# A change to a kernel

A Trainium2 kernel in raw Bass. Each change is traced through the code before it is run; then its result is given, and at the end why.

## The inputs

From the reference program:

~~~python
D_MODEL = 1024
BATCH = 1
SEQ = 256
DEPTH = 4
N_MIXERS = 3
HEAD_DIM = 64
RMS_EPS = 1e-6
SWA_Q_HEADS = D_MODEL // HEAD_DIM
SWA_KV_HEADS = SWA_Q_HEADS // 4
SWA_WINDOW = 128
ROPE_THETA = 150000.0
GLA_HEADS = 4
GLA_DK = D_MODEL // 2
GLA_DV = D_MODEL
GLA_RANK = 16
GLA_TAU = 16.0
GLA_CHUNK = 64
FOX_HEADS = D_MODEL // HEAD_DIM
FOX_BLOCK = 128
D_FF = -(-8 * D_MODEL // (3 * 256)) * 256
DEPTH_2 = 1
MIX_WIDTH = D_MODEL
WIDTH_A = MIX_WIDTH // 2
WIDTH_B = MIX_WIDTH - WIDTH_A
N_HEADS_A = WIDTH_A // HEAD_DIM
DIFF_V_DIM = 2 * HEAD_DIM
N_HEADS_B = WIDTH_B // DIFF_V_DIM
DILATED_PATTERNS = ((128, 1), (512, 4), (2048, 16))
D_FF_2 = 2816
CONV_WIDTH = 3
NUM_BUCKETS = 32
MAX_DISTANCE = 2048
N_BIAS_HEADS = N_HEADS_A + N_HEADS_B
Q_BLOCK = 128
EPS = 1e-6
NEG = -1e30
PROJ_WIDTH = 3 * WIDTH_A + 2 * N_HEADS_B * 2 * HEAD_DIM + WIDTH_B
_drawn_inputs = setup_inputs
def setup_inputs(seed=0):
    out = dict(first_inputs(seed))
    for name, value in second_inputs(seed + 1).items():
        if name != "x":
            out[name + "_2"] = value
    return out
def setup_inputs(seed=0):
    import zlib
    import numpy as np
    out = dict(_drawn_inputs(seed))
    spreads = {}
    factors = {'swa_sinks': 8.0,
     'gla_b_gate': 5.493,
     'gla_head_norm': 4.97,
     'q_norm_a_2': 8.0,
     'k_norm_a_2': 8.0,
     'q_norm_b_2': 6.807,
     'k_norm_b_2': 6.977,
     'lambda_q1_2': 3.159,
     'lambda_k1_2': 2.955,
     'lambda_q2_2': 16.102,
     'lambda_k2_2': 13.156,
     'conv_b_2': 5.098}
    for name, (base, spread) in spreads.items():
        noise = np.random.default_rng([zlib.crc32(name.encode()), seed]).standard_normal(out[name].shape)
        drawn = base * np.exp(spread * noise) if base else spread * noise
        out[name] = __import__('jax').numpy.asarray(drawn.astype(out[name].dtype))
    for name, factor in factors.items():
        out[name] = (out[name] * factor).astype(out[name].dtype)
    return out
~~~

## The kernel

This version passes the check below. Parts that the changes do not touch are left out, as marked.

~~~python
from contextlib import ExitStack
import math
import numpy as np
import concourse.bass as bass
from concourse import mybir
F32 = mybir.dt.float32
F32R = mybir.dt.float32r
BF16 = mybir.dt.bfloat16
ACT = mybir.ActivationFunctionType
ALU = mybir.AluOpType
AXX = mybir.AxisListType.X
P = 128
D = 1024
S = 256
C = D // P
FF = 2816
STEPS = FF // 256
UC = 256
UNIT = 2048
RAW = 6
CV = 3
ADA_UNITS = 12
EPS = 1e-6
NEG = -1.0e30
HD = 64
DK = 128
TAU = 16.0
SUB = 16
# ... lines 29 to 31 left out
IN_UNITS = {"swa": 6, "gla": 12, "fox": 12, "b2": 12}
OUT_UNITS = 4
FFN_UNITS = 3 * STEPS
# ... lines 35 to 42 left out
PAR_AT, PAR_N = columns([("c", 16), ("ada_b", 48 * 5), ("gain", 8 * 11), ("conv", 16 * STEPS), ("qkn", 4),
                         ("subln", 1), ("bgate", 4), ("hnorm", 2), ("lam", 4), ("sinks", 32), ("bf", 1),
                         ("rel", 12), ("gateup", 512)])
class Plan:
    def __init__(self, kinds):
        self.kinds = kinds
        self.n = len(kinds)
        self.uin, self.uout, self.uffn = [], [], []
        u = 0
# ... lines 52 to 66 stand in the diff
        for on_pool in self.pool_unit:
            p += on_pool
            v += not on_pool
            self.vec_count.append(v)
            self.pool_count.append(p)
        self.norm = []
        n = 0
        self.final_norm = None
        for k in kinds:
            if k == "b2":
                self.final_norm = n
                n += 1
# ... lines 79 to 86 stand in the diff
    if kind == "gla":
        return []
    out = []
# ... lines 90 to 94 left out
def program(nc, weights, ada, x_in, cst_in, par_in, w16_in, onehot_in, scratch, out, kinds=KINDS):
    plan = Plan(kinds)
# ... lines 97 to 99 left out
    with ctx:
        def sb(name, shape, dt=F32):
            return ctx.enter_context(nc.sbuf_tensor(name, shape, dt))
        def sem(name):
            return ctx.enter_context(nc.semaphore(name))
# ... lines 105 to 108 left out
        acc = sb("acc", [P, 2, 512])
        X = sb("X", [P, C, S])
        XN = sb("XN", [P, C, S])
        hhi = sb("hhi", [P, C, S], F32R)
        hlo = sb("hlo", [P, C, S], F32R)
        QT = sb("QT", [P, 8, S])
        KT = sb("KT", [P, 8, S])
        SCR = sb("SCR", [P, 6, 512])
# ... lines 117 to 119 left out
        PAR = sb("PAR", [P, PAR_N])
        w16hi = sb("w16hi", [P, 2, P], F32R)
        w16lo = sb("w16lo", [P, 2, P], F32R)
        RB = sb("RB", [P, 2, S])
        MOD = sb("MOD", [P, 2, 48])
        AFF = sb("AFF", [P, 2, C])
# ... lines 126 to 136 left out
        zeros = sb("zeros", [16, 512], BF16)
        LC = sb("LC", [16, 3, S])
        V = XN[:].rearrange("p c s -> p (c s)").rearrange("p (t n) -> p t n", t=2)
# ... lines 140 to 145 stand in the diff
            return PAR[:, PAR_AT[name] + a:PAR_AT[name] + a + n]
        ident, ones = cst("ident", P), cst("ones", P)
        def two(ap):
            return ap.rearrange("p (a b) -> p a b", a=2)
        def bc(ap, n):
            return ap.unsqueeze(1).to_broadcast([P, n, ap.shape[1]])
        par_in_s, cst_in_s, x_in_s, w16_in_s, oh_in_s = (sem(n) for n in ("par_loaded", "cst_loaded", "x_loaded", "w16_loaded", "onehot_loaded"))
# ... lines 153 to 158 stand in the diff
        ev_act, ev_vec = sem("projection_read_act"), sem("projection_read_vec")
        aux_in, aux_pe, aux_roots, aux_done = sem("aux_squares"), sem("aux_product"), sem("aux_roots"), sem("aux_done")
        small_pe = sem("narrow_projection")
        lc_done = sem("log_forget_ready")
        lc_act = sem("log_forget_act")
        s_ready, s_masked, st_max, att_exp, att_den = (sem(n) for n in ("scores_ready", "scores_masked", "max_ready", "exp_ready", "den_ready"))
        p_norm, p_comb, pt_ready, pt_read, pv_done = (sem(n) for n in ("probs_normalised", "probs_combined", "probs_transposed", "probs_copied", "pv_ready"))
        o_hi, o_lo = sem("out_hi"), sem("out_lo")
        d_sq, d_sum, d_root, d_o = sem("diff_squares"), sem("diff_sums"), sem("diff_roots"), sem("diff_out32")
        sg_done, a32_done, ahi_done, alo_done = sem("silu_gate"), sem("act_product"), sem("act_hi"), sem("act_lo")
        cv_act, cv_vec = sem("conv_centre"), sem("conv_sides")
        g_act, g_vec, g_pe, g_kt = sem("gla_act"), sem("gla_vec"), sem("gla_pe"), sem("gla_keys_copied")
        vec_link, act_link = sem("vec_link"), sem("act_link")
        pro_act, pro_vec, pro_pe = sem("prologue_act"), sem("prologue_vec"), sem("prologue_pe")
        bias_out = [sem(f"bias_stored{i}") for i in range(2)]
        bias_in = [sem(f"bias_loaded{i}") for i in range(2)]
        bias_add = sem("bias_counted")
        out_s = sem("stored")
# ... lines 177 to 358 left out
        def gla_pe(pe, narrow):
# ... lines 360 to 376 left out
            for h in range(4):
                pe.wait_ge(g_vec, gv[f"kf{h}"])
                for c in range(4):
                    for b in range(4):
                        r = 64 * (c % 2)
                        col = P * h + 64 * (c // 2) + SUB * b
# ... lines 383 to 410 left out
        def _(sp):
            def load_unit(u, add=0, more=0):
                s_ = u % RAW
                loop = not isinstance(add, int)
                src = weights[bass.ds(sp.snap(u + more) if loop else u, 1)].rearrange("a p n -> p (a n)")
                if u >= RAW:
                    if plan.pool_unit[u - RAW]:
                        need = plan.pool_count[u - RAW] + 2 * add
                        sp.wait_ge(lo_pool, sp.snap(need) if loop else need)
                    else:
                        need = plan.vec_count[u - RAW] + 4 * add
                        sp.wait_ge(lo_vec, sp.snap(need) if loop else need)
# ... lines 423 to 431 stand in the diff
                        sp.wait_ge(ada_acc, sp.snap(need) if loop else need)
                    if loop:
# ... lines 434 to 456 stand in the diff
                        if i == 3:
                            load_ada(ADA_UNITS * l + 11)
                f = plan.uffn[l]
                for u in range(9 if l == 0 else plan.uout[l], f):
# ... lines 461 to 466 stand in the diff
                    sp.wait_ge(g_vec, len(GV))
                with sp.Fori(0, 5) as i:
                    for st in range(2):
                        for j in range(3):
                            load_unit(f + 2 + 3 * st + j, add=i, more=6 * i)
# ... lines 472 to 477 left out
            sp.wait_ge(x_ready, 8 * plan.norms)
            sp.dma_start(out, X[:]).then_inc(out_s, 16)
            sp.wait_ge(out_s, 16)
        @block.gpsimd
        def _(pool):
            def lo(u, add=0):
                if not plan.pool_unit[u]:
                    return
                pool.wait_ge(hi_done, u + 1 + 6 * add)
                pool.tensor_tensor(wlo[:, u % CV, :], raw[:, u % RAW, :], whi[:, u % CV, :].bitcast(F32), ALU.subtract).then_inc(lo_pool, 1)
# ... lines 488 to 496 left out
            for l, kind in enumerate(kinds):
                for i in range(IN_UNITS[kind]):
                    lo(plan.uin[l] + i + 2)
                if kind == "b2":
                    def bias_load(g):
# ... lines 502 to 510 left out
                        for qt in range(2):
                            src = bass.AP(tensor=scratch.tensor, offset=h0 * P * 512 + P - 1 + P * (1 - qt),
                                          ap=[[511, P], [P * 512, nh], [1, S]])
                            dst = adar[:, g % 2, :].rearrange("p (h t s) -> p h t s", h=4, t=2)[:, 0:nh, qt, :]
# ... lines 515 to 553 left out
        def _(act):
# ... lines 555 to 559 left out
            def hi(u, add=0):
                act.wait_ge(raw_in[u % RAW], 16 * (u // RAW + 1) + 16 * add)
                if u >= CV:
                    act.wait_ge(pe_unit, u - CV + 1 + 6 * add)
                act.activation(whi[:, u % CV, :], raw[:, u % RAW, :], ACT.Copy).then_inc(hi_done, 1)
            def softmax_set():
                act.preload_act_table_set("natural_log_exp_and_others")
# ... lines 567 to 573 stand in the diff
                    else:
                        act.wait_ge(x_ready, 8 * (n - 1) + 2 * q + 2)
                    act.activation(XN[:, 2 * q:2 * q + 2, :], X[:, 2 * q:2 * q + 2, :], ACT.Square).then_inc(norm_sq, 1)
# ... lines 577 to 586 stand in the diff
            act.activation(w16hi[:].rearrange("p a b -> p (a b)"), SCR[:, 4, 0:2 * P], ACT.Copy).then_inc(pro_act, 1)
            softmax_set()
            if has_b2:
                for h in range(12):
# ... lines 591 to 593 left out
                    act.activation(SCR[:, h % 2, :], bank[h % 2][:], ACT.Copy).then_inc(pro_act, 1)
# ... lines 595 to 600 left out
            hi(1)
            for l, kind in enumerate(kinds):
# ... lines 603 to 609 stand in the diff
                    a = aux0[l] + aux.index(i)
                    if a >= 2:
                        act.wait_ge(aux_done, a - 1)
                    act.wait_ge(pe_unit, u0 + i + 1)
                    src = bank[IB[i % 4]][:]
                    act.activation(SCR[:, a % 2, :], src, ACT.Copy if kind == "swa" else ACT.Square).then_inc(aux_in if kind == "b2" else ev_act, 1)
# ... lines 616 to 621 left out
                for i in range(IN_UNITS[kind]):
# ... lines 623 to 625 left out
                    else:
                        act.wait_ge(pe_unit, u0 + i + 1)
                        src = bank[IB[i % 4]][:]
                        if kind == "swa":
                            dst, fn, sc = V[:, :, 0:UC], ACT.Copy, 1.0
                        elif kind == "b2":
                            dst, fn, sc = V[:, :, UC * {4: 0, 5: 1, 10: 2, 11: 3}[i]:][:, :, 0:UC], ACT.Copy, 1.0
                        elif kind == "gla":
                            if i < 4:
                                dst, fn, sc = QT[:, 2 * i:2 * i + 2, :], ACT.Copy, float(DK) ** -0.5 if i < 2 else 1.0
                            elif i < 8:
                                dst, fn, sc = V[:, :, UC * (i - 4):UC * (i - 3)], ACT.Copy, 1.0
                            else:
                                dst, fn, sc = KT[:, 2 * (i - 8):2 * (i - 8) + 2, :], ACT.Silu, 1.0
                        else:
                            if i < 8:
                                dst, fn, sc = (QT if i < 4 else KT)[:, 2 * (i % 4):2 * (i % 4) + 2, :], ACT.Copy, 1.0
                            else:
                                dst, fn, sc = V[:, :, UC * (i - 8):UC * (i - 7)], ACT.Copy, 1.0
# ... lines 645 to 659 left out
                for it in range(n + 5):
# ... lines 661 to 672 left out
                    if 0 <= j < n:
# ... lines 674 to 679 left out
                        act.activation(pt[J % 2][:, 0:w], bank[4 + J % 2][:, 0:w], ACT.Copy).then_inc(pt_read, 1)
                    j = it - 3
                    if 0 <= j < n and j % 2 == 1:
                        g, qt, nk, diff = jobs[l][j]
                        if not diff:
                            act.wait_ge(pv_done, j0 + j + 1)
                            act.activation(hhi[:, g, :], bank[6 + g % 2][:, 0:S], ACT.Copy).then_inc(o_hi, 1)
                        else:
# ... lines 688 to 691 left out
                            root(RB[:, 0, :], RB[:, 1, :], bank[6 + g % 2][:, S:2 * S], P, epsd).then_inc(d_root, 1)
                            act.wait_ge(d_o, k + 1)
# ... lines 694 to 700 stand in the diff
                    if kind == "b2":
                        for h in range(2):
                            act.wait_ge(pe_unit, (f if s_ == 0 else f + 2 + 3 * (s_ - 1)) + h + 1 + 6 * add)
                            if not (first and s_ == 0):
                                act.wait_ge(a32_done, STEPS * l + s_ + 2 * add)
                            for t in range(2):
                                w = PAR_AT["conv"] + 16 * s_ + 8 * h + 4 * t
                                dst = SCR[:, h, 256 * t:256 * t + 256]
# ... lines 709 to 712 left out
                        src = SCR[:, 0, :]
                    else:
                        act.wait_ge(pe_unit, (f if s_ == 0 else f + 2 + 3 * (s_ - 1)) + 1 + 6 * add)
                        if not (first and s_ == 0):
                            act.wait_ge(a32_done, STEPS * l + s_ + 2 * add)
                        src = bank[0][:]
                    act.activation(SCR[:, 2, :], src, ACT.Silu).then_inc(sg_done, 1)
# ... lines 720 to 737 left out
        def _(v):
# ... lines 739 to 743 left out
            def lo(u, add=0):
                if plan.pool_unit[u]:
                    return
                v.wait_ge(hi_done, u + 1 + 6 * add)
                v.tensor_tensor(wlo[:, u % CV, :], raw[:, u % RAW, :], whi[:, u % CV, :].bitcast(F32), ALU.subtract).then_inc(lo_vec, 1)
            def ada_sum(a, h, par_, blk, first=False):
                v.wait_ge(ada_in[h], 16 * a + 16)
                dst = acc[:, par_, :]
                for k in range(4):
                    w = adar[:, h, 512 * k:512 * k + 512]
                    cc = CC[:, 8 * blk + 4 * h + k:8 * blk + 4 * h + k + 1]
                    if h == 0 and k == 0:
                        if not first:
                            v.wait_ge(ada_t, a - 1)
                        v.tensor_scalar(dst, w, cc, None, ALU.mult).then_inc(ada_acc, 1)
# ... lines 759 to 808 stand in the diff
            v.wait_ge(cst_in_s, 16)
            link(v.tensor_scalar(nsink[:], par("sinks", 32), -1.0, None, ALU.mult))
            link(v.tensor_scalar(sublns[:], par("subln", 1), 1.0 - LAMBDA_INIT, None, ALU.mult))
            lq = par("lam", 4).rearrange("p (a b) -> p a b", b=2)
            v.tensor_tensor(lam[:, 0:2], lq[:, :, 0], lq[:, :, 1], ALU.mult).then_inc(pro_vec, 1)
# ... lines 814 to 825 stand in the diff
                link(v.tensor_scalar(lam[:, 5:6], lam[:, 4:5], -LAMBDA_INIT, None, ALU.add))
                link(v.tensor_scalar(lam[:, 4:5], lam[:, 5:6], -1.0, 1.0, ALU.mult, ALU.max))
                link(v.tensor_tensor(lam[:, 4:5], lam[:, 4:5], lam[:, 5:6], ALU.max))
                link(v.reciprocal(lam[:, 6:7], lam[:, 4:5]))
                link(v.tensor_tensor(lam[:, 7:8], lam[:, 6:7], lam[:, 5:6], ALU.mult))
                link(v.tensor_scalar(epsd[:], lam[:, 6:7], lam[:, 6:7], EPS, ALU.mult, ALU.mult))
                link(v.tensor_scalar(epsd[:], epsd[:], 1e-36, None, ALU.max))
            for l, kind in enumerate(kinds):
                if kind == "b2":
                    norm(plan.final_norm)
                if l == 0:
                    v.wait_ge(x_in_s, 16)
                affine(l, 0)
                norm(plan.norm[l], l, 0)
                u0 = plan.uin[l]
                aux = aux_units.get(kind, [])
                def aux_read(i):
                    k = aux.index(i)
                    a = aux0[l] + k
                    if kind == "swa":
# ... lines 846 to 853 left out
                        else:
                            for kv in range(4):
                                src = slice(64 * (kv % 2), 64 * (kv % 2) + 64)
# ... lines 857 to 861 left out
                    else:
                        v.wait_ge(aux_roots, a - aux0[l] + 1)
                        dst = QT if i in (0, 1, 6, 7) else KT
                        t0 = {0: 0, 1: 2, 2: 0, 3: 2, 6: 4, 7: 6, 8: 4, 9: 6}[i]
                        gcol = (0 if i in (0, 1) else 1 if i in (2, 3) else 2 if i in (6, 7) else 3)
                        v.scalar_tensor_tensor(out=dst[:, t0:t0 + 2, :].rearrange("p a b -> p (a b)"), in0=bank[IB[i % 4]][:], scalar=par("qkn", 1, gcol),
                                               in1=SCR[:, 3 + a % 2, :], op0=ALU.mult, op1=ALU.mult).then_inc(aux_done, 1)
# ... lines 869 to 883 stand in the diff
                        ada_read(ADA_UNITS * l + 11)
                    if i - 1 in aux:
                        aux_read(i - 1)
                if kind == "fox":
                    v.wait_ge(small_pe, 1)
                    v.tensor_scalar(LC[:, 0, :], bank[2][0:16, 0:S], par("bf", 1)[0:16], None, ALU.add).then_inc(lc_done, 1)
                    v.wait_ge(lc_act, 1)
                    link(v.scalar_tensor_tensor(out=LC[:, 0, :], in0=LC[:, 0, :], scalar=0.0, in1=LC[:, 1, :], op0=ALU.min, op1=ALU.subtract))
                    link(v.tensor_tensor_scan(LC[:, 1, :], ones[0:16, 0:1].to_broadcast([16, S]), LC[:, 0, :], 0.0, ALU.mult, ALU.add))
                    v.tensor_scalar(LC[:, 2, :], LC[:, 1, :], -8.0, None, ALU.mult)
                    v.tensor_scalar(LC[:, 0, :], LC[:, 1, :], 8.0, None, ALU.mult).then_inc(lc_done, 1)
                if kind == "gla":
                    gla_vec(v)
# ... lines 897 to 902 stand in the diff
                        v.wait_ge(s_ready, J + 1)
                        if it >= 3:
# ... lines 905 to 919 left out
                        v.scalar_tensor_tensor(out=t, in0=PS[:, 2 * (J % 2):2 * (J % 2) + 2, 0:nk], scalar=HD ** -0.5, in1=mask,
                                               op0=ALU.mult, op1=ALU.add).then_inc(s_masked, 1)
# ... lines 922 to 932 left out
                    if 0 <= j < n:
# ... lines 934 to 941 left out
                        else:
# ... lines 943 to 946 left out
                            v.scalar_tensor_tensor(out=t[:, 0, :], in0=t[:, 1, :], scalar=rd[:, 1:2], in1=t[:, 0, :], op0=ALU.mult, op1=ALU.add).then_inc(p_comb, 1)
                            v.wait_ge(p_comb, comb_of[l, j])
                    j = it - 3
                    if 0 <= j < n and j % 2 == 1:
                        g, qt, nk, diff = jobs[l][j]
                        o = 8 * l + g
                        if not diff:
                            v.wait_ge(o_hi, o + 1)
                            v.tensor_tensor(hlo[:, g, :], bank[6 + g % 2][:, 0:S], hhi[:, g, :].bitcast(F32), ALU.subtract).then_inc(o_lo, 1)
                        else:
                            k = g - 4
                            v.wait_ge(d_root, k + 1)
                            if k:
                                v.wait_ge(o_lo, o)
                            v.scalar_tensor_tensor(out=SCR[:, 5, S:2 * S], in0=bank[6 + g % 2][:, 0:S], scalar=sublns[:, 0:1], in1=RB[:, 1, :],
                                                   op0=ALU.mult, op1=ALU.mult).then_inc(d_o, 1)
# ... lines 963 to 974 stand in the diff
                                               op0=ALU.mult, op1=ALU.add).then_inc(x_ready, 1)
                affine(l, 1)
                norm(plan.norm[l] + 1, l, 1)
                f = plan.uffn[l]
                more = l + 1 < L
                a0 = ADA_UNITS * (l + 1)
                def ffn_act(s_, add=0):
                    if kind == "b2":
                        for h in range(2):
# ... lines 984 to 987 left out
                            for tap in range(2):
                                for t in range(2):
                                    w = PAR_AT["conv"] + 16 * s_ + 8 * h + 4 * t + (0 if tap == 0 else 2) + 32 * add
                                    src = b[:, t, 0:S - 1] if tap == 0 else b[:, t, 1:S]
                                    dst = d[:, t, 1:S] if tap == 0 else d[:, t, 0:S - 1]
# ... lines 993 to 1001 left out
                    if not (isinstance(add, int) and s_ == 0):
                        v.wait_ge(alo_done, STEPS * l + s_ + 2 * add)
                    v.tensor_tensor(SCR[:, 3, :], val, SCR[:, 2, :], ALU.mult).then_inc(a32_done, 1)
# ... lines 1005 to 1010 left out
                with v.Fori(0, 5) as i:
                    for st in range(2):
# ... lines 1013 to 1016 left out
                        if more:
                            ada_sum(a0 + 1 + st + 2 * i, 1, (a0 + 1 + st) % 2, blk_of(l + 1))
                        ffn_act(1 + st, add=i)
                        lo(f + 6 + 3 * st, add=i)
                        if more:
                            ada_reduce(a0 + st + 2 * i, (l + 1) % 2, 4 * st + 8 * i, 48 * (l + 1) + 4 * st + 8 * i)
# ... lines 1023 to 1030 stand in the diff
        def _(pe):
            def split_product(o, w, h, first, last):
                for n_, (a, b) in enumerate(((0, 0), (0, 1), (1, 0))):
                    m = pe.matmul(o, w(a), h(b), start=first and n_ == 0, stop=last and n_ == 2, skip_group_check=True)
                return m
            def unit_ready(u, add=0):
                wait_split(pe, u, 4 * add, 2 * add)
# ... lines 1038 to 1050 stand in the diff
                                m = pe.matmul(o, hs[x][:, c, P * t:P * t + P], wt(a), start=(c == 0 and n_ == 0), stop=(c == C - 1 and n_ == 2))
# ... lines 1052 to 1057 stand in the diff
                        pe.wait_ge(norm_sq, 4 * n + c // 2 + 1)
                    m = pe.matmul(bank[3][:, 0:S], ones, XN[:, c, :], start=(c == 0), stop=(c == C - 1))
# ... lines 1060 to 1087 stand in the diff
                sum_squares(plan.norm[l])
                u0 = plan.uin[l]
                aux = aux_units.get(kind, [])
# ... lines 1091 to 1102 left out
                token = {"swa": (5,), "gla": (4, 5, 6, 7), "fox": (8, 9, 10, 11), "b2": (4, 5, 10, 11)}[kind]
                before = norm_parts(plan.split_norm(plan.norm[l]))
                for i in range(IN_UNITS[kind]):
                    if i >= 4:
                        s_, n_ = reads[l, i - 4]
                        if s_ is ev_vec:
# ... lines 1109 to 1126 stand in the diff
                ea, ev = reads_end[l]
                pe.wait_ge(ev_act, ea)
# ... lines 1129 to 1135 stand in the diff
                if kind == "gla":
                    gla_pe(pe, narrow)
                n = len(jobs[l])
                j0 = job0[l]
                for it in range(n + 5):
                    if it < n:
# ... lines 1142 to 1156 left out
                    if 0 <= j < n:
# ... lines 1158 to 1166 left out
                        for h in range(1 if diff else 2):
                            for kt in range(nk // P):
                                m = pe.transpose(bank[4 + J % 2][:, nk * h + P * kt:nk * h + P * kt + P], t[:, h, P * kt:P * kt + P], ident)
                        m.then_inc(pt_ready, 1)
                    j = it - 3
                    if 0 <= j < n:
                        J = j0 + j
                        g, qt, nk, diff = jobs[l][j]
                        pe.wait_ge(pt_read, J + 1)
                        if g >= 2 and qt == 0:
                            pe.wait_ge(o_lo, 8 * l + g - 1)
                        pt = SCR[:, 3 + J % 2, :]
                        for h in range(1 if diff else 2):
                            if diff:
                                o, col, w = bank[6 + g % 2][:, P * qt:P * qt + P], 512 + P * (g - 4), P
                            else:
                                o, w = bank[6 + g % 2][64 * h:64 * h + 64, P * qt:P * qt + P], HD
                                col = HD * (g // 2 if kind == "swa" else 2 * g + h)
                            for kt in range(nk // P):
                                m = pe.matmul(o, V[:, kt, col:col + w], pt[:, nk * h + P * kt:nk * h + P * kt + P], start=(kt == 0), stop=(kt == nk // P - 1))
                        m.then_inc(pv_done, 1)
# ... lines 1188 to 1205 stand in the diff
                    if kind == "b2":
                        pe.wait_ge(cv_vec, 8 * (s_ - 1) + 4 * b + 4 + 16 * add)
                    else:
                        pe.wait_ge(sg_done if b == 0 else a32_done, STEPS * l + s_ + 2 * add)
                def down(u, s_, add=0):
                    unit_ready(u, add)
                    pe.wait_ge(alo_done, STEPS * l + s_ + 1 + 2 * add)
                    for c in range(C):
                        o = bank[4 + c // 2][:, S * (c % 2):S * (c % 2) + S]
# ... lines 1215 to 1223 stand in the diff
                    for st in range(2):
                        bank_free(1 + st, 0, i)
                        half(f + 2 + 3 * st, 0, i)
                        bank_free(1 + st, 1, i)
                        half(f + 3 + 3 * st, 1, i)
# ... lines 1229 to 1265 left out
def pack(i, kinds, source):
# ... lines 1267 to 1270 left out
    units, ada, ada_b, gains = [], [], [], []
    for kind, src in zip(kinds, source):
# ... lines 1273 to 1296 left out
    par = np.zeros((P, PAR_N), np.float32)
# ... lines 1298 to 1321 left out
def build(nc, shapes, kinds=KINDS):
    aps = {k: nc.dram_tensor(k, shape, F32, kind="ExternalInput").ap() for k, shape in shapes.items()}
    scratch = nc.dram_tensor("bias_rows", (12, P, 512), F32, kind="Internal").ap()
# ... lines 1325 to 1335 left out
~~~

## The check

Each version is built for the chip and then run in the instruction-level simulator with its race detector on. The run must end, and the outputs must be finite and agree with the reference within bounds. A version can fail by a data race, a semaphore race, a deadlock, NaN or inf, wrong values, a read of memory that it has not written, or a refusal by the build. The simulator fills memory that was never written with NaN and refuses most reads of bytes that still belong to an earlier tile.

## Change 1, to the kernel above

~~~diff
--- before.py
+++ after.py
@@ -52,15 +52,15 @@
         self.pool_unit = []
         for k in kinds:
             self.uin.append(u)
-            self.pool_unit += [i % 3 == 0 for i in range(IN_UNITS[k])]
+            self.pool_unit += [i % 3 == 1 for i in range(IN_UNITS[k])]
             u += IN_UNITS[k]
             self.uout.append(u)
             self.pool_unit += [False, True, False, False]
             u += OUT_UNITS
             self.uffn.append(u)
-            self.pool_unit += [i % 3 == 0 for i in range(FFN_UNITS)]
+            self.pool_unit += [i % 3 == 1 for i in range(FFN_UNITS)]
             u += FFN_UNITS
-        self.pool_unit.append(True)
+        self.pool_unit.append(False)
         self.units = u + 1
         self.vec_count, self.pool_count = [], []
         v = p = 0
@@ -79,8 +79,6 @@
             self.norm.append(n)
             n += 2
         self.norms = n
-    def h_count(self, n):
-        return 12 * n - (8 if self.final_norm is not None and n > self.final_norm else 0)
     def split_norm(self, n):
         return n - (self.final_norm is not None and n > self.final_norm)
 def attention_jobs(kind):
@@ -140,6 +138,8 @@
         PS = ctx.enter_context(nc.psum_tensor("PS", [P, 8, 512], F32))
         bank = [PS[:, i, :] for i in range(8)]
         IB = [0, 1, 4, 5]
+        ada_sums = PS[:, 2, 0:4]
+        ada_sums0 = PS[:, 7, 256:260]
         def cst(name, n, a=0):
             return CST[:, CST_AT[name] + a:CST_AT[name] + a + n]
         def par(name, n, a=0):
@@ -153,6 +153,7 @@
         raw_in = [sem(f"raw_loaded{i}") for i in range(RAW)]
         ada_in = [sem(f"ada_loaded{i}") for i in range(2)]
         hi_done, lo_vec, lo_pool, pe_unit = sem("hi_split"), sem("lo_split_vec"), sem("lo_split_pool"), sem("unit_multiplied")
+        y_done = sem("down_bank_done")
         ada_acc, ada_t, ada_mod = sem("ada_accumulated"), sem("ada_transposed"), sem("ada_reduced")
         norm_sq, norm_sum, norm_r, norm_h, norm_hi, norm_lo = (sem(n) for n in ("norm_squares", "norm_sums", "norm_roots", "norm_h32", "norm_hi", "norm_lo"))
         x_ready, aff_s = sem("x_updated"), sem("norm_affine")
@@ -423,9 +424,9 @@
                 if loop:
                     sp.nop()
                 sp.dma_start(raw[:, s_, :], src).then_inc(raw_in[s_], 16)
-            def load_ada(a):
+            def load_ada(a, chunks=(0, 1)):
                 loop = not isinstance(a, int)
-                for h in range(2):
+                for h in chunks:
                     src = ada[bass.ds(sp.snap(2 * a + h) if loop else 2 * a + h, 1)].rearrange("a p n -> p (a n)")
                     if loop or a:
                         need = 8 * (a - 1) + 4 * (h + 1)
@@ -434,23 +435,23 @@
                         sp.nop()
                     sp.dma_start(adar[:, h, :], src).then_inc(ada_in[h], 16)
             sp.dma_start(PAR[:], par_in).then_inc(par_in_s, 16)
+            sp.dma_start(SCR[0:32, 5, :], onehot_in).then_inc(oh_in_s, 16)
             load_ada(0)
-            sp.dma_start(X[:], x_in).then_inc(x_in_s, 16)
             sp.dma_start(CST[:], cst_in).then_inc(cst_in_s, 16)
             sp.dma_start(SCR[:, 4, 0:2 * P], w16_in).then_inc(w16_in_s, 16)
-            sp.dma_start(SCR[0:32, 5, :], onehot_in).then_inc(oh_in_s, 16)
             load_ada(1)
+            sp.dma_start(X[:], x_in).then_inc(x_in_s, 16)
             load_ada(2)
+            load_unit(0)
+            load_unit(1)
             load_ada(3)
+            load_unit(2)
             for l, kind in enumerate(kinds):
                 if l == 0:
-                    for i in range(3):
-                        load_unit(i)
                     for i in range(6):
-                        load_ada(4 + i)
+                        if i < 4:
+                            load_ada(4 + i // 2, (i % 2,))
                         load_unit(i + 3)
-                    load_ada(10)
-                    load_ada(11)
                 else:
                     for i in range(IN_UNITS[kind]):
                         load_unit(plan.uin[l] + i)
@@ -461,6 +462,9 @@
                     load_unit(u)
                 load_unit(f)
                 load_unit(f + 1)
+                if l == 0:
+                    for a in range(6, ADA_UNITS):
+                        load_ada(a)
                 more = l + 1 < L
                 a0 = ADA_UNITS * (l + 1)
                 if kind == "gla":
@@ -567,7 +571,7 @@
             def root(dst_log, dst, src, width, eps=epsb):
                 link(act.activation(dst_log, src, ACT.Ln, scale=1.0 / width, bias=eps[:]))
                 return act.activation(dst, dst_log, ACT.Exp, scale=-0.5)
-            def norm(n):
+            def norm(n, l=None, which=0):
                 for q in range(4):
                     if n == 0:
                         act.wait_ge(x_in_s, 16)
@@ -577,10 +581,9 @@
                 act.wait_ge(norm_sum, n + 1)
                 root(RB[:, 0, :], RB[:, 1, :], bank[3][:, 0:S], D).then_inc(norm_r, 1)
                 if n != plan.final_norm:
-                    m = plan.split_norm(n)
-                    for q in range(4):
-                        act.wait_ge(norm_h, plan.h_count(n) + 3 * q + 3)
-                        act.activation(hhi[:, 2 * q:2 * q + 2, :], XN[:, 2 * q:2 * q + 2, :], ACT.Copy).then_inc(norm_hi, 1)
+                    for k in range(C):
+                        act.wait_ge(norm_h, C * plan.split_norm(n) + k + 1)
+                        act.activation(hhi[:, k, :], XN[:, k, :], ACT.Identity, bias=MOD[:, l % 2, 24 * which + k:24 * which + k + 1]).then_inc(norm_hi, 1)
             act.wait_ge(par_in_s, 16)
             act.activation(CC[:], par("c", 16), ACT.Silu).then_inc(pro_act, 1)
             act.wait_ge(w16_in_s, 16)
@@ -603,7 +606,7 @@
                 softmax_set()
                 if kind == "b2":
                     norm(plan.final_norm)
-                norm(plan.norm[l])
+                norm(plan.norm[l], l, 0)
                 u0 = plan.uin[l]
                 aux = aux_units.get(kind, [])
                 def aux_copy(i):
@@ -694,7 +697,7 @@
                             act.activation(hhi[:, g, :], SCR[:, 5, S:2 * S], ACT.Copy).then_inc(o_hi, 1)
                 for i in range(OUT_UNITS):
                     hi(plan.uout[l] + i + 2)
-                norm(plan.norm[l] + 1)
+                norm(plan.norm[l] + 1, l, 1)
                 f = plan.uffn[l]
                 def ffn_gate(s_, add=0):
                     first = isinstance(add, int)
@@ -759,50 +762,42 @@
                     else:
                         v.wait_ge(ada_acc, 8 * a + 4 * h + k)
                         v.scalar_tensor_tensor(out=dst, in0=w, scalar=cc, in1=dst, op0=ALU.mult, op1=ALU.add).then_inc(ada_acc, 1)
-            def ada_reduce(a, lp, col, bias_col):
+            def ada_reduce(a, lp, col, bias_col, src=ada_sums):
                 v.wait_ge(ada_t, a + 1)
-                m = MOD[:, lp, bass.ds(col, 4)]
-                v.tensor_reduce(m, bank[2][:].rearrange("p (a b) -> p a b", b=P), AXX, ALU.add).then_inc(ada_mod, 1)
-                v.wait_ge(ada_mod, 2 * a + 1)
-                v.tensor_tensor(m, m, PAR[:, bass.ds(PAR_AT["ada_b"] + bias_col, 4)], ALU.add).then_inc(ada_mod, 1)
+                v.tensor_tensor(MOD[:, lp, bass.ds(col, 4)], src, PAR[:, bass.ds(PAR_AT["ada_b"] + bias_col, 4)], ALU.add).then_inc(ada_mod, 1)
             def blk_of(l):
                 return 1 if kinds[l] == "b2" else 0
             def ada_all(a):
                 l = a // ADA_UNITS
                 for h in range(2):
                     ada_sum(a, h, a % 2, blk_of(l), first=a < 2)
-            def ada_read(a):
+            def ada_read(a, src=ada_sums):
                 l, j = divmod(a, ADA_UNITS)
-                ada_reduce(a, l % 2, 4 * j, 48 * l + 4 * j)
+                ada_reduce(a, l % 2, 4 * j, 48 * l + 4 * j, src)
             def affine(l, which):
-                v.wait_ge(ada_mod, 2 * (ADA_UNITS * l + (3 if which == 0 else 9)) + 2)
+                v.wait_ge(ada_mod, ADA_UNITS * l + (3 if which == 0 else 9) + 1)
                 sc = MOD[:, l % 2, 8 + 24 * which:16 + 24 * which]
                 v.scalar_tensor_tensor(out=AFF[:, which, :], in0=sc, scalar=1.0, in1=par("gain", 8, 8 * plan.norm[l] + 8 * which),
                                        op0=ALU.add, op1=ALU.mult).then_inc(aff_s, 1)
                 v.wait_ge(aff_s, 2 * l + which + 1)
             def norm(n, l=None, which=0):
                 v.wait_ge(norm_r, n + 1)
-                c = plan.h_count(n)
-                def lows(q):
-                    m = plan.split_norm(n)
-                    v.wait_ge(norm_hi, 4 * m + q + 1)
-                    v.tensor_tensor(hlo[:, 2 * q:2 * q + 2, :], XN[:, 2 * q:2 * q + 2, :], hhi[:, 2 * q:2 * q + 2, :].bitcast(F32), ALU.subtract).then_inc(norm_lo, 1)
-                for q in range(4):
-                    s_ = slice(2 * q, 2 * q + 2)
-                    v.tensor_tensor(XN[:, s_, :], X[:, s_, :], bc(RB[:, 1, :], 2), ALU.mult).then_inc(norm_h, 1)
-                    c += 1
-                    v.wait_ge(norm_h, c)
-                    for k in (2 * q, 2 * q + 1):
-                        if l is None:
-                            v.tensor_scalar(X[:, k, :], XN[:, k, :], par("gain", 1, 8 * n + k), None, ALU.mult).then_inc(x_ready, 1)
-                        else:
-                            v.tensor_scalar(XN[:, k, :], XN[:, k, :], AFF[:, which, k:k + 1], MOD[:, l % 2, 24 * which + k:24 * which + k + 1],
-                                            ALU.mult, ALU.add).then_inc(norm_h, 1)
-                            c += 1
-                    if l is not None and q >= 1:
-                        lows(q - 1)
+                def low(k):
+                    v.wait_ge(norm_hi, C * plan.split_norm(n) + k + 1)
+                    v.scalar_tensor_tensor(out=hlo[:, k, :], in0=XN[:, k, :], scalar=MOD[:, l % 2, 24 * which + k:24 * which + k + 1],
+                                           in1=hhi[:, k, :].bitcast(F32), op0=ALU.add, op1=ALU.subtract).then_inc(norm_lo, 1)
+                for k in range(C):
+                    if l is None:
+                        v.scalar_tensor_tensor(out=X[:, k, :], in0=X[:, k, :], scalar=par("gain", 1, 8 * n + k), in1=RB[:, 1, :],
+                                               op0=ALU.mult, op1=ALU.mult).then_inc(x_ready, 1)
+                    else:
+                        v.scalar_tensor_tensor(out=XN[:, k, :], in0=X[:, k, :], scalar=AFF[:, which, k:k + 1], in1=RB[:, 1, :],
+                                               op0=ALU.mult, op1=ALU.mult).then_inc(norm_h, 1)
+                        if k >= 2:
+                            low(k - 2)
                 if l is not None:
-                    lows(3)
+                    low(C - 2)
+                    low(C - 1)
             link(v.memset(zeros[:], 0.0))
             v.memset(epsb[:], EPS).then_inc(pro_vec, 1)
             v.wait_ge(par_in_s, 16)
@@ -814,12 +809,13 @@
             v.wait_ge(pro_act, 2)
             v.tensor_tensor(w16lo[:].rearrange("p a b -> p (a b)"), SCR[:, 4, 0:2 * P], w16hi[:].rearrange("p a b -> p (a b)").bitcast(F32), ALU.subtract).then_inc(pro_vec, 1)
             for a in range(4):
+                if a == 3:
+                    lo(0)
+                    lo(1)
                 ada_all(a)
                 if a >= 1:
                     ada_read(a - 1)
             ada_read(3)
-            lo(0)
-            lo(1)
             if has_b2:
                 v.wait_ge(pro_act, 15)
                 link(v.tensor_tensor(lam[:, 4:5], lam[:, 3:4], lam[:, 2:3], ALU.subtract))
@@ -869,15 +865,10 @@
                         v.wait_ge(aux_done, a + 1)
                 for i in range(IN_UNITS[kind]):
                     lo(u0 + i + 2)
-                    if l == 0 and i < 6:
-                        ada_all(4 + i)
-                        if i >= 1:
-                            ada_read(4 + i - 1)
-                    if l == 0 and i == 5:
-                        for a in (10, 11):
-                            ada_read(a - 1)
-                            ada_all(a)
-                        ada_read(11)
+                    if l == 0 and i < 4:
+                        ada_sum(4 + i // 2, i % 2, (i // 2) % 2, blk_of(l))
+                    if l == 0 and i in (3, 5):
+                        ada_read(4 + i // 4)
                     if l > 0 and i == 2:
                         ada_all(ADA_UNITS * l + 11)
                     if l > 0 and i == 4:
@@ -897,6 +888,8 @@
                 n = len(jobs[l])
                 j0 = job0[l]
                 for it in range(n + 5):
+                    if l == 0 and it >= 4 and it % 2 == 0 and 6 + it // 2 - 2 < ADA_UNITS:
+                        ada_read(6 + it // 2 - 2, ada_sums0)
                     if it < n:
                         J = j0 + it
                         g, qt, nk, diff = jobs[l][it]
@@ -963,12 +956,14 @@
                             v.wait_ge(d_o, k + 1)
                             v.wait_ge(o_hi, o + 1)
                             v.tensor_tensor(hlo[:, g, :], SCR[:, 5, S:2 * S], hhi[:, g, :].bitcast(F32), ALU.subtract).then_inc(o_lo, 1)
+                    if l == 0 and it < 2 * (ADA_UNITS - 6):
+                        ada_sum(6 + it // 2, it % 2, (it // 2) % 2, blk_of(l))
                 xb = 8 * plan.norm[l]
                 for i in range(OUT_UNITS):
                     lo(plan.uout[l] + i + 2)
                     v.wait_ge(pe_unit, plan.uout[l] + i + 1)
                     if i == 0:
-                        v.wait_ge(ada_mod, 2 * (ADA_UNITS * l + 5) + 2)
+                        v.wait_ge(ada_mod, ADA_UNITS * l + 5 + 1)
                     for t in range(2):
                         k = 2 * i + t
                         v.scalar_tensor_tensor(out=X[:, k, :], in0=bank[IB[i]][:, S * t:S * t + S], scalar=MOD[:, l % 2, 16 + k:17 + k], in1=X[:, k, :],
@@ -1023,8 +1018,11 @@
                 if more:
                     lo(plan.uin[l + 1] + 1)
                     ada_read(a0 + 10)
-                v.wait_ge(pe_unit, f + FFN_UNITS)
                 for k in range(8):
+                    if k < 6:
+                        v.wait_ge(y_done, 3 * l + k // 2 + 1)
+                    else:
+                        v.wait_ge(pe_unit, f + FFN_UNITS)
                     v.scalar_tensor_tensor(out=X[:, k, :], in0=bank[4 + k // 2][:, S * (k % 2):S * (k % 2) + S], scalar=MOD[:, l % 2, 40 + k:41 + k],
                                            in1=X[:, k, :], op0=ALU.mult, op1=ALU.add).then_inc(x_ready, 1)
         @block.tensor
@@ -1038,13 +1036,11 @@
             hs = (hhi, hlo)
             ws = (whi, wlo)
             acts = (ahi, alo)
-            def project(u, b, token_major=False, before=None):
+            def project(u, b, token_major=False):
                 unit_ready(u)
                 for t in range(2):
                     o = bank[b][:, S * t:S * t + S]
                     for c in range(C):
-                        if before and t == 0:
-                            before(c)
                         wt = lambda a: ws[a][:, u % CV, UC * c:UC * c + UC]
                         if token_major:
                             for n_, (a, x) in enumerate(((0, 0), (0, 1), (1, 0))):
@@ -1052,6 +1048,19 @@
                         else:
                             m = split_product(o, lambda a: wt(a)[:, P * t:P * t + P], lambda x: hs[x][:, c, :], c == 0, c == C - 1)
                 m.then_inc(pe_unit, 1)
+            def project_pair(u, before):
+                for b in range(2):
+                    pe.matmul(bank[b][:], zeros[:, 0:P], zeros[:], start=True, stop=True)
+                unit_ready(u)
+                unit_ready(u + 1)
+                for c in range(C):
+                    before(c)
+                    for b in range(2):
+                        for t in range(2):
+                            m = split_product(bank[b][:, S * t:S * t + S], lambda a: ws[a][:, (u + b) % CV, UC * c + P * t:UC * c + P * t + P],
+                                              lambda x: hs[x][:, c, :], False, c == C - 1)
+                        if c == C - 1:
+                            m.then_inc(pe_unit, 1)
             def sum_squares(n):
                 for c in range(C):
                     if c % 2 == 0:
@@ -1060,28 +1069,31 @@
                 m.then_inc(norm_sum, 1)
             def norm_parts(m):
                 def before(c):
-                    if c % 2 == 0:
-                        pe.wait_ge(norm_lo, 4 * m + c // 2 + 1)
+                    pe.wait_ge(norm_lo, C * m + c + 1)
                 return before
-            def ada_turn(a, par_, first=False):
+            def ada_turn(a, par_, first=False, dst=ada_sums):
                 pe.wait_ge(ada_acc, 8 * a + 8)
                 if not first:
-                    pe.wait_ge(ada_mod, 2 * a)
+                    pe.wait_ge(ada_mod, a)
                 for k in range(4):
-                    m = pe.transpose(bank[2][:, P * k:P * k + P], acc[:, par_, P * k:P * k + P], ident)
+                    m = pe.matmul(dst[:, k:k + 1], acc[:, par_, P * k:P * k + P], ones[:, 0:1], start=True, stop=True)
                 m.then_inc(ada_t, 1)
             pe.wait_ge(cst_in_s, 16)
             if has_b2:
                 pe.wait_ge(oh_in_s, 16)
                 pe.wait_ge(par_in_s, 16)
                 for h in range(12):
+                    if h and h % 3 == 0:
+                        ada_turn(h // 3 - 1, (h // 3 - 1) % 2, first=h == 3)
                     if h >= 2:
                         pe.wait_ge(pro_act, 2 + h - 1)
                     pe.matmul(bank[h % 2][:], par("rel", 1, h)[0:32].to_broadcast([32, P]), SCR[0:32, 5, :], start=True, stop=True).then_inc(pro_pe, 1)
                 pe.wait_ge(pro_vec, 2)
                 pe.matmul(bank[7][:, 0:2], ones, lam[:, 0:2], start=True, stop=True).then_inc(pro_pe, 1)
-            for a in range(4):
-                ada_turn(a, a % 2, first=a == 0)
+                ada_turn(3, 1)
+            else:
+                for a in range(4):
+                    ada_turn(a, a % 2, first=a == 0)
             for l, kind in enumerate(kinds):
                 if kind == "b2":
                     sum_squares(plan.final_norm)
@@ -1109,18 +1121,18 @@
                             pe.wait_ge(aux_done, aux0[l] + aux.index(i - 4) + 1)
                         else:
                             pe.wait_ge(s_, n_)
-                    project(u0 + i, IB[i % 4], i in token, before if i == 0 else None)
+                    if i == 0:
+                        project_pair(u0, before)
+                    elif i > 1:
+                        project(u0 + i, IB[i % 4], i in token)
                     if i - 1 in aux:
                         aux_product(i - 1)
-                    if l == 0 and i < 6:
-                        ada_turn(4 + i, i % 2)
-                    if l == 0 and i == 5:
-                        ada_turn(10, 0)
-                        ada_turn(11, 1)
+                    if l == 0 and i in (2, 4):
+                        ada_turn(4 + i // 4, i // 4)
                     if l > 0 and i == 3:
                         ada_turn(ADA_UNITS * l + 11, 1)
                 def narrow(w):
-                    pe.wait_ge(ada_mod, 2 * (ADA_UNITS * l + 12))
+                    pe.wait_ge(ada_mod, ADA_UNITS * (l + 1))
                     for c in range(C):
                         m = split_product(bank[2][0:16, 0:S], lambda a: (w16hi, w16lo)[a][:, w, 16 * c:16 * c + 16], lambda x: hs[x][:, c, :], c == 0, c == C - 1)
                     return m
@@ -1129,7 +1141,7 @@
                 if aux:
                     pe.wait_ge(aux_done, aux0[l] + len(aux))
                 if jobs[l]:
-                    pe.wait_ge(ada_mod, 2 * ADA_UNITS * (l + 1))
+                    pe.wait_ge(ada_mod, ADA_UNITS * (l + 1) if l else 6)
                 if kind == "fox":
                     narrow(1).then_inc(small_pe, 1)
                     pe.wait_ge(lc_done, 2)
@@ -1188,18 +1200,19 @@
                         if diff and qt == 1:
                             pe.wait_ge(d_sq, g - 4 + 1)
                             pe.matmul(bank[6 + g % 2][:, S:2 * S], ones, SCR[:, 5, 0:S], start=True, stop=True).then_inc(d_sum, 1)
-                for i in range(OUT_UNITS):
-                    project(plan.uout[l] + i, IB[i], False, (lambda c: pe.wait_ge(o_lo, 8 * l + c + 1)) if i == 0 else None)
+                    if l == 0 and it >= 3 and it % 2 == 1 and 6 + (it - 3) // 2 < ADA_UNITS:
+                        ada_turn(6 + (it - 3) // 2, ((it - 3) // 2) % 2, dst=ada_sums0)
+                project_pair(plan.uout[l], lambda c: pe.wait_ge(o_lo, 8 * l + c + 1))
+                for i in range(2, OUT_UNITS):
+                    project(plan.uout[l] + i, IB[i])
                 sum_squares(plan.norm[l] + 1)
                 f = plan.uffn[l]
                 before = norm_parts(plan.split_norm(plan.norm[l] + 1))
-                def half(u, b, add=0, before=None):
+                def half(u, b, add):
                     unit_ready(u, add)
                     for t in range(2):
                         o = bank[b][:, S * t:S * t + S]
                         for c in range(C):
-                            if before and t == 0:
-                                before(c)
                             m = split_product(o, lambda a: ws[a][:, u % CV, UC * c + P * t:UC * c + P * t + P], lambda x: hs[x][:, c, :], c == 0, c == C - 1)
                     m.then_inc(pe_unit, 1)
                 def bank_free(s_, b, add):
@@ -1215,9 +1228,10 @@
                         for t in range(2):
                             m = split_product(o, lambda a: ws[a][:, u % CV, D * t + P * c:D * t + P * c + P],
                                               lambda x: acts[x][:, s_ % 2, S * t:S * t + S], False, True)
+                        if s_ == STEPS - 1 and c % 2 and c < C - 1:
+                            m.then_inc(y_done, 1)
                     m.then_inc(pe_unit, 1)
-                half(f, 0, before=before)
-                half(f + 1, 1)
+                project_pair(f, before)
                 for b in range(4, 8):
                     pe.matmul(bank[b][:], zeros[:, 0:P], zeros[:], start=True, stop=True)
                 with pe.Fori(0, 5) as i:
~~~

### Trace

1. The diff, in order.
- Plan: `pool_unit` takes `i % 3 == 1`; the padding unit becomes False; `h_count` goes.
- Names: `ada_sums` is bank 2 columns 0:4, `ada_sums0` is bank 7 columns 256:260; `y_done` is new.
- sp: `load_ada` takes chunks; prologue loads are reordered; ada 6..11 load after `load_unit(f + 1)`.
- ACT norm: eight Identity steps with a MOD bias.
- DVE: `ada_reduce` is one add and one `ada_mod`; `norm` fuses gain and root; sums 6..11 enter layer 0's attention; the last X update waits on `y_done`.
- PE: `project_pair` zeroes banks 0 and 1 and interleaves two units; `ada_turn` is four one-column matmuls; turns move into the rel loop and the attention.

2. Does the unit split stay consistent over the FFN loop? A body handles six units, two with index 1 mod 3, so pool gains 2 and vec 4, matching `2 * add` and `4 * add`. In the last trip (i = 4), `lo(f + 6 + 3 * st)` with st = 1 is f+9+24 = f+33, the next layer's unit 0. The flag consulted is that of f+9, index 9 of the FFN, False; unit 0 of any layer is False, and the padding unit is False too. The three agree. Pool's own calls are partly left out.

3. Does the new `ada_turn` compute the old number? `acc[:, par_, P*k:P*k+P]` is stationary with K=128, M=128, and `ones[:, 0:1]` moves, so row m of column k is the sum of acc column 128k+m over partitions. That equals transpose then reduce. The four start flags clear bits, not data, as the Trainium skill's PSUM page states, and each column is a finished group. DVE reads one PSUM and one SBUF input, which is legal.

4. Do the prologue counts deadlock? PE at h=3, 6, 9 runs turns 0, 1, 2; turn 2 needs `ada_acc` 24 and `ada_mod` 2. DVE at a=2 finishes sum 2, then `ada_read(1)` gives `ada_mod` 2. Only then does a=3 call `lo(0)`, which waits for ACT's `hi(0)`, after the twelve copies that PE can now feed. Unit 0 is loaded after `load_ada(2)`, which needs only sums of 1. No cycle appears. The 12 rel copies and their banks 0/1 are separate from bank 2.

5. Layer 0's projections: DVE sums a=4 at i=0,1 and a=5 at i=2,3; PE turns 4 at i=2 and 5 at i=4; DVE reads 4 at i=3 and 5 at i=5. Turn 5 needs `ada_mod` 5, reached by read 4. The job gate is 6, which is reads 0..5. The counts close.

6. Attention of layer 0: sums at it=0..11 make a=6..11; turns at PE it=3,5,..,13; reads at DVE it=4,6,..,14. Middle trip: turn 8 at it=7 needs `ada_acc` 72, complete after DVE it=5, and `ada_mod` 8, from read 7 at DVE it=6. The last is turn 11 at it=13 and read 11 at it=14. `affine(0,1)` waits for 10 and the output update for 6. sp can load these: unit f+1 replaces a unit six earlier, whose lo part DVE finished during the projections. `acc` parity is guarded by `ada_t >= a - 1`.

7. Does bank 7 collide? With the usual g, qt order of jobs, group 1 is read by ACT and DVE at it=6, columns 0:256, while turn 8 on PE at it=7 writes 256:260. The PSUM page says any same-bank, same-quadrant access by two engines collides, even at different columns. The printed `o_lo` guard before job 4's PV asks only for group 0. PE at it=7 also transposes an earlier job after its normalisation; whether that normalisation follows the `hlo` read on DVE lies in lines 922 to 941, left out. Bytes do not overlap. This stays open.

8. Same bank, other direction: read 8 opens DVE it=8; PE's next bank 7 write is PV job 6 at it=9, after transposes whose probabilities wait for DVE's work after that read if they lag by two jobs. That offset is also in left-out lines. Start bits cleared by a turn hurt no PV sum, since each PV group ends within its block.

9. `project_pair`: zeros has K=16, written by the first linked memset, and PE waits `pro_vec` 2 behind it. For input and FFN pairs `sum_squares` precedes, so X is updated and earlier reads of banks 0/1 are over. For the output pair of an attention layer, the last transposes follow the score reads. After GLA the zeros no longer wait on `o_lo`; which banks GLA reads last is left out. `pe_unit` rises once for bank 0 and once for bank 1, in unit order, and CV=3 holds two live units.

10. Norm: hhi is XN plus shift, rounded; hlo is (XN + shift) - hhi, both eight counts per split norm, matching `C * m + c + 1`. The shift is written before `affine` passes its `ada_mod` 4 (or 10). Writing XN follows `norm_r`, behind PE's reads of the squares. The final norm writes X in place after its squares were read.

11. `y_done` rises at c=1,3,5 of the last step, three a layer, once banks 4, 5, 6 are complete; k=6,7 wait for the unit. DVE then reads banks that PE has left.

12. Weighing: values, counts and cycles close on the printed lines. The riskiest new access is turn 8 into bank 7 beside group 1's readout; its closing order would come through the transposes' wait on the probabilities, in left-out lines. The zeros after GLA come second. Neither is shown to fail, so the forecast leans narrowly to a pass, with a bank race as the alternative.

Verdict before the run: it passes the check (chance of passing: 56 in 100).

### Result

The version failed with a data race.

~~~text
PsumBankConflict: PSUM bank conflict (core 0): DVE READ(PS) and the earlier PE WRITE(PS) both use PSUM bank 7, partitions 0-31, and nothing orders them: the earlier instruction is PE instruction #386 and engine DVE is only synchronized with PE instructions through #380.
Prior Instruction I-6428 :  PE Matmult out=[dt.float32@PS_set+3712:[[4096, 64], [1, 128]]] in=[dt.float32@SCR_set+2176:[[3072, 128], [1, 128]], dt.float32@XN_set+1024:[[2048, 128], [1, 64]]] start_tensor_calc=False stop_tensor_calc=True tile_size=(128, 64) tile_position=(0, 0) 
Current Instruction I-3441 : DVE TensorTensor wait:S[ada_transposed]>=8 out=[dt.float32@MOD_set+28:[[96, 128], [1, 4]]] in=[dt.float32@PS_set+3840:[[4096, 128], [1, 4]], dt.float32@PAR_set+44:[[1092, 128], [1, 4]]] op=AluOpType.add  update:S[ada_reduced]++1
~~~

## Trying a fix

The DVE read waits for `ada_transposed` 8 and writes MOD+28 = 4*7: read 7, at DVE it=6. Its operand PS+3840 is bank 7, column 256 (`ada_sums0`). The PE write at 3712 is bank 7, column 128, 64 wide: job 3's PV (group 1, qt 1), at PE it=6. Turn 7 ends PE it=5, and nothing holds that PV until read 7 is done. The new `dst=ada_sums0` shares the bank; disjoint columns do not help. The odd-group PVs of jobs 2 to 11 are to wait for `ada_mod`: turns before job j there number (j+1)//2, so 6+(j+1)//2. The reverse slip is at turns 8 and 10 (it=7, 11): no printed wait covers groups 1 and 3, so they wait for `o_lo` 2 and 4. Waiting at PE, the writer, keeps the turns in the attention.

~~~diff
--- before.py
+++ after.py
@@ -1188,4 +1188,6 @@
                         if g >= 2 and qt == 0:
                             pe.wait_ge(o_lo, 8 * l + g - 1)
+                        if l == 0 and g % 2 and j < 2 * (ADA_UNITS - 6):
+                            pe.wait_ge(ada_mod, 6 + (j + 1) // 2)
                         pt = SCR[:, 3 + J % 2, :]
                         for h in range(1 if diff else 2):
@@ -1202,4 +1204,6 @@
                             pe.matmul(bank[6 + g % 2][:, S:2 * S], ones, SCR[:, 5, 0:S], start=True, stop=True).then_inc(d_sum, 1)
                     if l == 0 and it >= 3 and it % 2 == 1 and 6 + (it - 3) // 2 < ADA_UNITS:
+                        if it >= 7:
+                            pe.wait_ge(o_lo, 2 * ((it - 3) // 4))
                         ada_turn(6 + (it - 3) // 2, ((it - 3) // 2) % 2, dst=ada_sums0)
                 project_pair(plan.uout[l], lambda c: pe.wait_ge(o_lo, 8 * l + c + 1))
~~~

Jobs 2, 3, 6, 7, 10, 11 now wait for 7 to 12 reads, each begun by DVE no later than the same `it`, before its scores. Turns 8 to 11 wait for `o_lo` 2, 2, 4, 4, stored by DVE one or more iterations earlier. No cycle appears on the printed lines. The remaining risk is a fault hidden so far, likeliest the early zeros of banks 0 and 1 after GLA. Chance of passing: 66 in 100.

The patched version failed with a data race.

~~~text
RaceCondition: Single-core race (core 0)
WRITE(raw) without proper synchronization with prior op READ(raw) which is DVE instruction #332, but this WRITE is only synchronized with DVE instructions through #331. The current op is SDMA packets on HWDGE queue of SP (qSPDynamicHW) engines 0,1,2,3,4,5,6,7,8,9,10,11,12,13,14,15 (#62 on engine 0).
Prior Instruction I-3862 : DVE TensorTensor wait:S[hi_split]>=R[DVE_tmp_3859] out=[dt.float32r@wlo_set+2048:[[6144, 128], [1, 2048]]] in=[dt.float32@raw_set+2048:[[12288, 128], [1, 2048]], dt.float32@whi_set+2048:[[6144, 128], [1, 2048]]] op=AluOpType.subtract  update:S[lo_split_vec]++1
[cut]
~~~

### A second try, on top of the first

The bank conflict is gone; the run now shows a race it hid. A DVE `lo` inside the loop (register wait) reads raw+2048, slot 1; SP overwrites it, synchronised through DVE #331, not #332. Layer 0 has f = 10. `load_unit(f + 3, add=i)` consults the flag of f-3 = 7, output unit 1, which is True, so it waits for `lo_pool`. From i=1 the slot's earlier unit has FFN index 3 mod 6, which `i % 3 == 1` moved to DVE. Output units are FFN indices -4..-1, and only -2 is 1 mod 3: the list must be False, False, True, False. That line serves every layer. Separately, `project_pair` dropped GLA's `o_lo` order before writing banks 0 and 1, likely the first fault's kind; one wait restores it.

~~~diff
--- before.py
+++ after.py
@@ -56,5 +56,5 @@
             u += IN_UNITS[k]
             self.uout.append(u)
-            self.pool_unit += [False, True, False, False]
+            self.pool_unit += [False, False, True, False]
             u += OUT_UNITS
             self.uffn.append(u)
@@ -1207,4 +1207,6 @@
                             pe.wait_ge(o_lo, 2 * ((it - 3) // 4))
                         ada_turn(6 + (it - 3) // 2, ((it - 3) // 2) % 2, dst=ada_sums0)
+                if kind == "gla":
+                    pe.wait_ge(o_lo, 8 * l + 8)
                 project_pair(plan.uout[l], lambda c: pe.wait_ge(o_lo, 8 * l + c + 1))
                 for i in range(2, OUT_UNITS):
~~~

Units f-4 to f+1 now carry the flags of the units six later, so each trip's wait names the engine that read the slot, and 2 and 4 per trip fit. Pool's left-out calls likely follow the same flags. The GLA wait asks for a count that the pair needed anyway, so no cycle comes from it. Later layers have likely not run yet and may hide another fault. Chance of passing: 73 in 100.

The patched version passed the check.

The run confirms that the patched program passes; it was not run on a chip. Both reported faults are cured: banks by waits, raw slots by flags that agree across `f`. The new list also mends `load_unit(f + 4, add=i)`, which from i=1 on waited for `lo_vec` where Pool reads. In the first message the product covers 64 partitions and 128 columns; it is not 64 columns wide. That message shows the need for the wait before job 3 only. Whether jobs 2, 6 and 10 or the turns needed the first try's other waits depends on left-out lines, and the `o_lo` waits of turns 9 and 11 repeat those of turns 8 and 10. The GLA wait is a guess at left-out lines; there it gives up the output pair's chunk-by-chunk overlap with `o_lo`.

## Why change 1 failed

The rule is that of the Trainium skill's PSUM page: two engines are kept apart by bank and 32-partition quadrant, not by column. Before the change every layer 0 sum went through bank 2, and `pe.wait_ge(ada_mod, 2 * ADA_UNITS * (l + 1))` held the attention's jobs until all of them were read. The change relaxed that count to 6 for layer 0 and moved the other six sums into a bank that the jobs write.

A chip would be harmed where the accesses overlap: the page reports `PSUM_COLLISION` and wrong data in the colliding reads.

The second fault has its own rule. A wait in a loop is chosen once, when the code is built, so, unless another wait orders the read, the unit that chooses it must have the same reader as the slot's earlier unit in each later trip. The old list had True at FFN index -3, in step with `i % 3 == 0`; the change moved the FFN flags and left the list.

The trace in hindsight. Step 8 stopped short. It asked the right question, DVE's read against PE's next bank 7 write, but tried only read 8, whose next such product is "PV job 6 at it=9". Read 7 was not tried. Turn 7 falls between the two jobs of group 1, so PE returns to bank 7 one trip later. The printed `j = it - 3` and `6 + g % 2`, with the job order that step 7 assumes, show this. By the same arithmetic reads 9 and 11 meet jobs 7 and 11 (not run without the waits).

Step 12 then ranked turn 8 against group 1's readout first. That suspicion was fair: in DVE trip it=6, read 7, which turn 8 waits for, precedes the `hlo` subtraction of group 1, so `ada_mod` does not order it. The patched version orders it by `o_lo`; no run shows whether left-out lines ordered it already.

Step 2 checked the counts per trip and the flags that `lo` consults, and these hold. It did not check the flag that `load_unit` consults, `plan.pool_unit[u - RAW]`, which in the loop falls on output units for four of the six loads. Step 12's lean to a pass was wrong: on the printed lines `load_unit(f + 3, add=i)` already waits for the wrong engine.

Step 9's question about the zeros after GLA is still not answered here: the patched version adds a wait there.

To carry over. When a small result is parked in a PSUM bank that a pipelined loop still writes, list each trip's next writer of that bank, odd and even trips alike, and, where the two share a 32-partition quadrant, look for an order by waits, direct or through another engine, from the read to that writer, whatever the columns. Do the same from the loop's own readers of the bank to the write that parks the result. When a pattern that assigns work to engines is shifted, follow each place that consults it, across the boundaries of a loop too.
